# A change to a kernel

A Trainium2 kernel in raw Bass. Each change is traced through the code before it is run; then its result is given, and at the end why.

## The inputs

From the reference program:

~~~python
D_MODEL = 1024
BATCH = 1
SEQ = 256
DEPTH = 2
N_A_LAYERS = DEPTH // 2
N_B_LAYERS = DEPTH - N_A_LAYERS
LRU_WIDTH = 1280
LRU_BLOCK = 256
LRU_HEADS = LRU_WIDTH // LRU_BLOCK
CONV_WIDTH = 4
LRU_C = 8.0
N_HEADS = 8
N_KV_HEADS = 4
HEAD_DIM = 128
KV_GROUP = N_HEADS // N_KV_HEADS
MOBA_BLOCK = 256
MOBA_TOPK = 3
Q_CHUNK = 16
REL_BUCKETS = 32
REL_MAX_DIST = 128
D_FF = -(-8 * D_MODEL // (3 * 256)) * 256
RMS_EPS = 1e-6
NEG_INF = -1e30
PLE_DIM = 256
D_MIX = D_MODEL
MLA_HEADS = 8
MLA_NOPE = 64
MLA_ROPE = 32
MLA_V = 64
Q_LORA = 256
KV_LORA = 128
DIL_HEADS = 8
DIL_HEAD_DIM = 64
DIL_CONFIGS = ((128, 1), (512, 4), (2048, 16))
D_FF_2 = 2816
MACARON = 0.5
ROPE_THETA = 10000.0
EPS = 1e-6
Q_BLOCK = 128
NEG = -1e30
N_NORMS = 8
MLA_WIDTH = MLA_HEADS * MLA_V
DIL_WIDTH = DIL_HEADS * DIL_HEAD_DIM
N_IN = Q_LORA + KV_LORA + MLA_ROPE + 3 * DIL_WIDTH
_drawn_inputs = setup_inputs
def setup_inputs(seed=0):
    out = dict(first_inputs(seed))
    for name, value in second_inputs(seed + 1).items():
        if name != "x":
            out[name + "_2"] = value
    return out
def setup_inputs(seed=0):
    import zlib
    import numpy as np
    out = dict(_drawn_inputs(seed))
    spreads = {}
    factors = {'norm_mix': 8.0,
     'norm_ffn': 6.23,
     'lru_b_gates': 8.0,
     'kv_mod_b': 3.214,
     'kv_norm': 8.0,
     'rel_bias': 3.537,
     'q_norm_2': 8.0,
     'kv_norm_2': 4.403,
     'group_out_norm_2': 3.312}
    for name, (base, spread) in spreads.items():
        noise = np.random.default_rng([zlib.crc32(name.encode()), seed]).standard_normal(out[name].shape)
        drawn = base * np.exp(spread * noise) if base else spread * noise
        out[name] = __import__('jax').numpy.asarray(drawn.astype(out[name].dtype))
    for name, factor in factors.items():
        out[name] = (out[name] * factor).astype(out[name].dtype)
    return out
~~~

## The kernel

This version passes the check below. Parts that the changes do not touch are left out, as marked.

~~~python
import math
from contextlib import ExitStack
import numpy as np
import concourse.bass as bass
from concourse import mybir
F32 = mybir.dt.float32
F32R = mybir.dt.float32r
I32 = mybir.dt.int32
ALU = mybir.AluOpType
ACT = mybir.ActivationFunctionType
P = 128
S = 256
D = 1024
CH = D // P
# ... lines 15 to 17 left out
LCH = LRU // P
LHEADS = 5
HEADS = 8
# ... lines 21 to 23 left out
EPS = 1e-6
# ... lines 25 to 63 left out
def u2(l, k):
    return 4 + 4 * l + k
def ss_at(u):
    return 4 * (u - sum(u > u2(l, 3) for l in range(LAYERS2)))
# ... lines 68 to 94 left out
def build(nc, stream, mods, x_t, x_d, rows_d, cols_d, onehot, rb_t, masks, pos, p_t, out):
    scratch = nc.dram_tensor("bias_rows", (HEADS, P, 512), F32, kind="Internal").ap()
    with ExitStack() as ctx:
        def sb(name, shape, dt=F32):
            return ctx.enter_context(nc.sbuf_tensor(name, shape, dt))
        def sem(name):
            return ctx.enter_context(nc.semaphore(name))
        bank = [ctx.enter_context(nc.psum_tensor(f"bank{i}", [P, 512], F32)) for i in range(8)]
        raw = sb("raw", [P, RING, DINNER])
        w_hi = sb("w_hi", [P, RING, DINNER], F32R)
        w_lo = sb("w_lo", [P, RING, DINNER], F32R)
        x = sb("x", [P, 2, D])
        x_in = x[:, :, :].rearrange("p t d -> p (t d)").rearrange("p (c s) -> p c s", c=CH)
        a_hi = sb("a_hi", [P, LCH, S], F32R)
        a_lo = sb("a_lo", [P, LCH, S], F32R)
        hid_hi = sb("hid_hi", [P, 2, 2, S], F32R)
        hid_lo = sb("hid_lo", [P, 2, 2, S], F32R)
        sq = sb("sq", [P, CH, S])
        rs0 = sb("rs0", [P, S])
        nwt = sb("nwt", [P, S])
# ... lines 115 to 121 stand in the diff
        ones = sb("ones", [P, P])
        ident = sb("ident", [P, P])
        cols = sb("cols", [P, NCOLS])
        modc = sb("modc", [P, MOD_GROUPS * 16])
        cs = sb("cs", [P, CH])
        scale1 = sb("scale1", [P, 5 * CH])
        lam = sb("lam", [P, 8, LCH])
        shared = sb("shared", [P, 4 * 2048])
        mod_raw = shared[:, 0:4096].rearrange("p (r n) -> p r n", r=2)
        mod_acc = shared[:, 4096:8192].rearrange("p (r n) -> p r n", r=2)
        f_tok = shared[:, 0:2048].rearrange("p (t d) -> p t d", t=2)
# ... lines 133 to 137 left out
        work = sb("work", [P, 10752])
# ... lines 139 to 165 left out
        bias = area(7168, HEADS, 384)
# ... lines 167 to 191 left out
        eps = sb("eps", [P, 1])
        warm = sb("warm", [P, 1])
        rb_sb = sb("rb_sb", [32, HEADS])
        def col(name, k):
            return cols[:, COL_AT[name] + k:COL_AT[name] + k + 1]
# ... lines 197 to 205 left out
        hi_ready, lo_ready, slab_done = sem("hi_ready"), sem("lo_ready"), sem("slab_done")
        bank_done = sem("bank_done")
        sq_ready, stat_ready, rs0_ready = sem("sq_ready"), sem("stat_ready"), sem("rs0_ready")
        ss_ready, b_ready, rs_ready = sem("piece_squares_summed"), sem("first_half_mean_ready"), sem("token_rsqrt_ready")
        token_step, r_ready = sem("token_newton"), sem("token_rstd_ready")
# ... lines 211 to 218 left out
        nt_ready, nh_ready, nl_ready = sem("normed_ready"), sem("normed_hi_ready"), sem("normed_lo_ready")
# ... lines 220 to 250 left out
        scan_step, z_ready, zh_ready, zl_ready = sem("scan_step"), sem("z_ready"), sem("z_hi_ready"), sem("z_lo_ready")
        qkv_act, qkv_dve, rope_step = sem("qkv_copied_act"), sem("qkv_copied_dve"), sem("rope_step")
# ... lines 253 to 259 stand in the diff
        ph_ready, pl_ready = sem("p_hi_ready"), sem("p_lo_ready")
        pg_ready = sem("ple_gate_ready")
# ... lines 262 to 267 left out
        def ss(p):
            return stat[:, p:p + 1]
        def half_mean(t):
            return stat[:, 4 + t:5 + t]
        def mean_sq(t):
            return stat[:, 6 + t:7 + t]
        def rs_tok(t):
            return stat[:, 8 + t:9 + t]
        def newt_a(t):
            return stat[:, 10 + t:11 + t]
        def newt_b(t):
            return stat[:, 12 + t:13 + t]
        def r_tok(t):
            return stat[:, 14 + t:15 + t]
# ... lines 282 to 288 stand in the diff
            sp.dma_start(x[:, :, :], x_t.rearrange("(c p) s -> p c s", p=P)).then_inc(s_x, 16)
            sp.wait_ge(mod_step, 9)
# ... lines 291 to 307 left out
        def _(pool):
# ... lines 309 to 314 left out
            nc.gpsimd.memset(eps[:, :], EPS).then_inc(eps_ready, 1)
# ... lines 316 to 342 left out
            def row_load(n):
                if n:
                    pool.wait_ge(f_ready, 4 * n)
                pool.dma_start(grow[:, :], rows_d[n:n + 1, :].to_broadcast([P, D])).then_inc(grow_landed, 16)
# ... lines 347 to 369 left out
            pool.wait_ge(nl_ready, before(APPLY_CHUNKS, A_FFN1) + CH)
            pool.dma_start(pos_i, pos).then_inc(s_late, 16)
            pool.dma_start(fin_row, rows_d[UPDATES:UPDATES + 1, :].to_broadcast([P, D])).then_inc(fin_landed, 16)
# ... lines 373 to 375 left out
            for l in range(LAYERS2):
# ... lines 377 to 379 left out
                for h in range(4):
                    r = slice(32 * rope_slot(h), 32 * rope_slot(h) + 32)
                    ins = nc.gpsimd.tensor_tensor(out=(k_odd if h % 2 else k_even)[r, h // 2::2, :], in0=kr[r, :].unsqueeze(1).to_broadcast([32, 2, S]),
# ... lines 383 to 385 left out
                for h in range(4):
                    r = slice(32 * rope_slot(h), 32 * rope_slot(h) + 32)
                    ins = nc.gpsimd.tensor_tensor(out=q_mla[r, h::4, :], in0=rt_q[r, 0:2, :], in1=rt_q[r, 2:4, :], op=ALU.add)
# ... lines 389 to 394 left out
        def _(pe):
# ... lines 396 to 487 left out
            def ffn(i, b, ap, between):
# ... lines 489 to 496 left out
                def down(j, ready, slot, par, first=False, last=False):
                    pe.wait_ge(lo_ready, ready)
                    pe.wait_ge(hl_ready, j + (f0 + 1))
                    sums_slab(slot, hid_hi[:, par], hid_lo[:, par], first, last).then_inc(slab_done, 1)
# ... lines 501 to 605 left out
            for i in range(LHEADS):
                need_slab(B_LOUT + i)
                pe.wait_ge(zl_ready, i + 1)
                sums_slab(B_LOUT + i, a_hi[:, 2 * i:2 * i + 2], a_lo[:, 2 * i:2 * i + 2], i == 0, i == LHEADS - 1).then_inc(slab_done, 1)
# ... lines 610 to 632 left out
            def queries(i):
# ... lines 634 to 644 left out
            def out_slab(i, pieces=range(4)):
                need_slab(B_O + i)
                pe.wait_ge(o_done, 2 * i + 2)
                return sums_slab(B_O + i, a_hi[:, 2 * i:2 * i + 2], a_lo[:, 2 * i:2 * i + 2], i == 0, i == 3, pieces)
            attention(list(range(HEADS)),
                      lambda k, t: [(q_a[:, k, t * P:(t + 1) * P], k_a[:, k // 2, 0:P * (t + 1)])],
                      lambda k: (lambda kt: v_a[:, kt, (k // 2) * P:(k // 2 + 1) * P], bank[4 + k % 2][:, 0:256], k - 1 if k >= 2 else None),
                      {-1: lambda: queries(3), 0: lambda: pe.wait_ge(qkv_act, 8), HEADS: lambda: out_slab(0, (2, 3))})
# ... lines 653 to 655 left out
            out_slab(0, (1,)).then_inc(slab_done, 1)
            for i in range(1, 4):
                out_slab(i).then_inc(slab_done, 1)
# ... lines 659 to 663 left out
            for l in range(LAYERS2):
# ... lines 665 to 707 left out
                def queries():
                    need_slab(sQ)
                    pe.wait_ge(nl_ready, before(APPLY_CHUNKS, apply2(l, LA_QLAT)) + 2)
                    for k, out in enumerate((bank[3], bank[2], bank[6], bank[7])):
                        if k == 0:
                            pe.wait_ge(qkv_act, c0 + 4)
                        for c in range(2):
                            for m in range(2):
                                mm = product(out[:, m * S:(m + 1) * S], *weights(sQ, c * 1024 + (2 * k + m) * P, P),
                                             a_hi[:, 8 + c, :], a_lo[:, 8 + c, :], start=(c == 0 and m == 0), stop=(c == 1))
# ... lines 718 to 720 left out
                def copied():
                    pe.wait_ge(qkv_act, c0 + 8)
                def mla_ready():
# ... lines 724 to 733 left out
                def pv(k):
                    h = k % HEADS
                    v = v_dil if k < HEADS else v_mla
# ... lines 737 to 743 stand in the diff
                            if t == 1 and c % 2:
                                mm.then_inc(o_turned, 1)
                def out_slab(i, pieces=range(4)):
                    need_slab(base2(l, M_OUT) + i)
                    pe.wait_ge(nl_ready, before(APPLY_CHUNKS, apply2(l, LA_GDIL)) + 2 * i + 2)
# ... lines 749 to 761 stand in the diff
                keep_warm(6)
                turn_x(u2(l, 1), x, residual(u2(l, 1)))
                ffn(3 + 2 * l, base2(l, M_FFN), apply2(l, LA_PRE2), lambda: mean_row(4 * l + 2))
                def embed(*pieces):
                    return sums_slab(base2(l, M_PLE), hid_hi[:, 1], hid_lo[:, 1], True, False, pieces, 0)
                u = u2(l, 2)
# ... lines 768 to 787 left out
        def _(act):
            made = [0]
            def split_to(n):
                for s in range(made[0], min(n, SLABS)):
                    act.wait_ge(landed[s % RING], 16 * (s // RING + 1))
                    if s >= RING:
                        act.wait_ge(slab_done, s - RING + 1)
                    act.copy(w_hi[:, s % RING, :], raw[:, s % RING, :]).then_inc(hi_ready, 1)
                made[0] = max(made[0], min(n, SLABS))
            def squares(n, src, ready):
                for c in range(NORM_CHUNKS[n]):
                    ready(c)
                    act.activation(sq[:, norm_at(n) + c, :], src(c), ACT.Square).then_inc(sq_ready, 1)
            def rsqrt(n, features):
# ... lines 802 to 804 left out
                act.activation(rs0[:, :], bank[stat_bank(n)][:, 0:S], ACT.Abs_reciprocal_sqrt, scale=1.0 / features,
                               bias=eps[:, :]).then_inc(rs0_ready, 1)
            def warm_up():
                act.activation(warm[:, :], eps[:, :], ACT.Abs_reciprocal_sqrt)
            def piece_done(phase, slab, p):
                if p < 3:
# ... lines 811 to 820 stand in the diff
                for b4 in range(4):
                    act.wait_ge(turned, 4 * u + b4 + 1)
                    for m in range(2):
                        act.activation(a_hi[:, 2 * b4 + m, :], bank[4 + b4][:, m * S:(m + 1) * S], ACT.Copy, scale=gain(2 * b4 + m)).then_inc(nh_ready, 1)
            def pre_squares(u):
                for p in range(4):
                    act.wait_ge(x_ready, x_at(u, p) if u > U_FFN1 else 4 * X_FINAL + p + 1)
                    square_into(x[:, p // 2, 512 * (p % 2):512 * (p % 2) + 512], spare[:, p, :], pre_sums[:, p:p + 1]).then_inc(pp_ready, 1)
            def pre_rsqrt(v, row=True):
                act.wait_ge(pv_ready, v + 1)
                act.activation(pre_rs, pre_mean, ACT.Abs_reciprocal_sqrt).then_inc(prs_ready, 1)
# ... lines 832 to 834 left out
            def gain2(l, k):
                return lambda c: col("gains2", 64 * l + CH * k + c)
            def normed_hi(ap, out, shift=None, free=None, at=0, chunks=None):
                for c in chunks or range(APPLY_CHUNKS[ap]):
# ... lines 839 to 845 left out
                    ins.then_inc(nh_ready, 1)
            def x_norm(u, ap, scale, shift):
                warm_up()
                for p in range(4):
                    act.wait_ge(x_ready, x_at(u, p))
                    square_into(x[:, p // 2, 512 * (p % 2):512 * (p % 2) + 512], spare[:, p, :], ss(p)).then_inc(ss_ready, 1)
# ... lines 852 to 859 left out
                if ap == A_KV:
                    for b4 in range(4):
                        act.copy(sq[:, 2 * b4:2 * b4 + 2, :].rearrange("p c s -> p (c s)"), bank[4 + b4][:, :]).then_inc(xc_ready, 1)
            def affine_pair(ap, b4, src, scale, shift, free=None):
                for m in range(2):
                    c = 2 * b4 + m
                    act.activation(affine[:, c, :], src(m), ACT.Identity, scale=scale(c), bias=shift(c)).then_inc(tmp_ready, 1)
                for m in range(2):
# ... lines 868 to 871 left out
                    act.copy(a_hi[:, c, :], affine[:, c, :]).then_inc(nh_ready, 1)
# ... lines 873 to 880 left out
            def ffn(i, b):
                f0 = FJ * i
                def silu(j, par, done):
                    if i >= 2:
                        act.wait_ge(gate_scaled, (j if j is not None else par) + (FJ * (i - 2) + 1))
# ... lines 886 to 930 left out
            act.activation(cs[:, :], cols[:, COL_AT["c"]:COL_AT["c"] + CH], ACT.Silu).then_inc(cs_ready, 1)
# ... lines 932 to 934 left out
            act.activation(lam[:, 1, :], lam[:, 0, :], ACT.Exp, scale=-1.0).then_inc(lam_act, 1)
# ... lines 936 to 945 left out
            for i in range(5):
# ... lines 947 to 957 left out
                for m in range(2):
                    c = 2 * i + m
                    ins = act.activation(xc[:, c, :], sums[:, m * S:(m + 1) * S], ACT.Identity,
                                         scale=col("conv_w", 3 * LCH + c), bias=col("conv_b", c))
# ... lines 962 to 970 left out
            for hd in range(LHEADS):
                act.wait_ge(conv_done, hd + 1)
                act.copy(a_hi[:, 2 * hd:2 * hd + 2, :], xc[:, 2 * hd:2 * hd + 2, :]).then_inc(xch_ready, 1)
            act.wait_ge(s_rows, 16)
            for hd in range(LHEADS):
                for k, dst in enumerate((r_g, i_g)):
# ... lines 977 to 980 left out
                    for m in range(2):
                        c = 2 * hd + m
                        ins = act.activation(dst[:, c, :], bank[(2 * hd + k) % 4][:, m * S:(m + 1) * S], ACT.Sigmoid,
                                             bias=col("b_gates", k * LCH + c))
# ... lines 985 to 997 left out
            for hd in range(LHEADS):
                act.wait_ge(z_ready, hd + 1)
                act.copy(a_hi[:, 2 * hd:2 * hd + 2, :], i_g[:, 2 * hd:2 * hd + 2, :]).then_inc(zh_ready, 1)
# ... lines 1001 to 1018 left out
            for t, n in ((0, P), (1, 256)):
                skew = bass.AP(tensor=scratch.tensor, offset=255 - P * t, ap=[[511, P], [512 * P, HEADS], [1, n]])
                act.dma_start(bias[:, :, P * t:P * t + n], skew).then_inc(s_bias, 16)
            def queries(i):
                act.wait_ge(slab_done, B_Q + i + 1)
                act.activation(q_a[:, 2 * i:2 * i + 2, :], bank[i][:, :].rearrange("p (c s) -> p c s", c=2), ACT.Copy,
                               scale=P ** -0.5).then_inc(qkv_act, 1)
# ... lines 1026 to 1028 left out
            def attention(heads, copy_out=None, at={}, by_token=False):
                n = len(heads)
                def exps(k):
# ... lines 1032 to 1036 left out
                    for t, (lo, hi) in enumerate(((0, P), (P, 384))):
                        total = esum[:, k // HEADS, t, k % HEADS:k % HEADS + 1] if by_token else ssum[:, h % 2, t:t + 1]
                        ins = act.activation(dst[:, h % 2, lo:hi], src[:, h % 2, lo:hi], ACT.Exp, scale=-1.0,
                                             bias=nmax[:, h % 2, t:t + 1], accum_out=total)
# ... lines 1041 to 1047 left out
                for k in range(-2, n + 1):
# ... lines 1049 to 1054 left out
                    if copy_out is not None and k >= 1:
                        copy_out(k - 1)
            def moba_out(h):
                act.wait_ge(pv_done, h + 1)
                act.copy(a_hi[:, h, :], bank[4 + h % 2][:, 0:256]).then_inc(oh_done, 1)
            attention(list(range(HEADS)), moba_out, {0: lambda: queries(3)})
            split_to(B_FFN1 + 2)
            x_norm(U_MOBA, A_FFN1, lambda c: scale1[:, 4 * CH + c:4 * CH + c + 1], lambda c: modcol(G_A1, CH + c))
            split_to(B_FFN1 + 3)
# ... lines 1064 to 1076 stand in the diff
                pre_squares(u)
                split_to(base2(l) + 3)
                pre_rsqrt(4 * l)
# ... lines 1080 to 1084 left out
                u = u2(l, 0)
                post(u, 4 + 3 * l, b - 1)
# ... lines 1087 to 1093 left out
                def values(i):
                    for t in range(2):
                        ins = act.activation(v_dil[:, t, 256 * i:256 * (i + 1)], bank[2 + i][:, 256 * t:256 * (t + 1)], ACT.Copy,
                                             scale=pre_r[:, t:t + 1])
# ... lines 1098 to 1101 left out
                for i in range(4):
# ... lines 1103 to 1109 left out
                    if i == 2:
                        rsqrt(norm2(l, L_QLAT), 256)
                        normed_hi(apply2(l, LA_QLAT), lambda c: a_hi[:, 8 + c, :])
# ... lines 1113 to 1115 left out
                act.wait_ge(rows_zero, 4)
                act.wait_ge(slab_done, b + 7)
                act.wait_ge(rpre_ready, 4 * l + 2)
# ... lines 1119 to 1124 stand in the diff
                        ins = act.copy(dst[r, 2 * k:2 * k + 2, :], bank[1 + k][r, :].rearrange("p (c s) -> p c s", c=2))
                    ins.then_inc(qkv_act, 1)
                act.wait_ge(up_done, UP2 * l + 4)
# ... lines 1128 to 1134 stand in the diff
                        for m in range(2):
# ... lines 1136 to 1164 stand in the diff
                pre_rsqrt(4 * l + 2)
                split_to(bf + 4)
                pre_row_copy(4 * l + 2)
                ffn(3 + 2 * l, bf)
                act.wait_ge(slab_done, bf + 3 * FJ)
                act.copy(hid_hi[:, 1], ptok[:, l]).then_inc(ph_ready, 1)
                split_to(bf + 3 * FJ + 3)
                u = u2(l, 2)
                post(u, 6 + 3 * l, bf + 3 * FJ - 1)
# ... lines 1174 to 1176 left out
                def gated_squares(i):
                    for t in range(2):
                        act.wait_ge(pf_ready, 2 * (4 * l + i) + t + 1)
                        square_into(f_tok[:, t, 256 * i:256 * i + 256], sq[:, 4 * t + i, :], ple_sums[:, 4 * t + i:4 * t + i + 1]).then_inc(pg_free, 1)
                        if i == 3:
                            token_rsqrt(u2(l, 3), t, ple_sums[:, 4 * t + 3:4 * t + 4], (pg_free, 2 * (4 * l + 3) + t + 1))
                split_to(bf + 3 * FJ + 5)
                act.wait_ge(rpre_ready, 4 * l + 4)
                for i in range(4):
# ... lines 1186 to 1188 left out
                    for t in range(2):
                        ins = act.activation(gate_s[:, i % 2, t * S:(t + 1) * S], bank[4 + i][:, t * S:(t + 1) * S], ACT.Sigmoid,
                                             scale=pre_r[:, t:t + 1])
# ... lines 1192 to 1197 left out
        def _(dve):
            made = [0]
            trig = [0]
            def split_to(n):
                for s in range(made[0], min(n, SLABS)):
                    if s in POOL_LOW:
                        continue
                    if s - 1 in POOL_LOW:
                        dve.wait_ge(lo_ready, s)
                    dve.wait_ge(hi_ready, s + 1)
                    dve.tensor_tensor(w_lo[:, s % RING, :], raw[:, s % RING, :], w_hi[:, s % RING, :].bitcast(F32),
                                      ALU.subtract).then_inc(lo_ready, 1)
                made[0] = max(made[0], min(n, SLABS))
            steps = [0]
            def mod(g, kc):
# ... lines 1213 to 1215 left out
                for h in range(2):
# ... lines 1217 to 1222 left out
                    else:
                        dve.wait_ge(mod_step, u - 1)
                        ins = dve.scalar_tensor_tensor(out=acc, in0=mod_slots[slot], scalar=cs[:, kc:kc + 1], in1=acc,
# ... lines 1226 to 1238 left out
            def scale_of(k, g, at, gain):
                dve.wait_ge(modc_ready, g + 1)
                dve.scalar_tensor_tensor(out=scale1[:, CH * k:CH * k + CH], in0=modc[:, 16 * g + at:16 * g + at + CH], scalar=1.0,
                                         in1=cols[:, gain:gain + CH], op0=ALU.add, op1=ALU.mult).then_inc(scale_ready, 1)
            def root(n, features):
# ... lines 1244 to 1246 left out
                dve.scalar_tensor_tensor(out=nwt[:, :], in0=bank[stat_bank(n)][:, 0:S], scalar=EPS * features, in1=nwt[:, :],
# ... lines 1248 to 1255 left out
            def turned_low(ap, gain):
                at = before(APPLY_CHUNKS, ap)
                for c in range(CH):
                    dve.wait_ge(nh_ready, at + (c | 1) + 1)
                    dve.scalar_tensor_tensor(out=a_lo[:, c, :], in0=bank[4 + c // 2][:, (c % 2) * S:(c % 2 + 1) * S], scalar=gain(c),
                                             in1=a_hi[:, c, :].bitcast(F32), op0=ALU.mult, op1=ALU.subtract).then_inc(nl_ready, 1)
            n_tok = [0]
            def tlink(ins):
# ... lines 1264 to 1280 stand in the diff
                n_pv[0] += 1
                ins.then_inc(pv_step, 1)
                dve.wait_ge(pv_step, n_pv[0])
            def pre_root(v, row=True):
                dve.wait_ge(pp_ready, 4 * v + 4)
                plink(dve.tensor_tensor(pre_mean, pre_sums[:, 0:4:2], pre_sums[:, 1:4:2], ALU.add))
                dve.tensor_scalar(pre_mean, pre_mean, 1.0 / D, EPS, ALU.mult, ALU.add).then_inc(pv_ready, 1)
# ... lines 1288 to 1299 left out
            def add_gated(u, slab):
# ... lines 1301 to 1303 left out
                for t in range(2):
                    for h in range(2):
# ... lines 1306 to 1310 left out
                        if h:
                            dve.wait_ge(ss_ready, ss_at(u) + 2 * t + 1)
                            first_mean(u, t, ss(2 * t))
                for t in range(2):
                    dve.wait_ge(ss_ready, ss_at(u) + 2 * t + 2)
                    token_root(u, t, ss(2 * t + 1))
                    for h in range(2):
# ... lines 1318 to 1322 left out
                        else:
                            dve.tensor_scalar(half(f_one, t, h), half(x, t, h), r_tok(t), None, ALU.mult).then_inc(xn_ready, 1)
            def affine_low(ap):
                at = before(APPLY_CHUNKS, ap)
                for c in range(CH):
                    dve.wait_ge(nh_ready, at + c + 1)
                    dve.tensor_tensor(a_lo[:, c, :], affine[:, c, :], a_hi[:, c, :].bitcast(F32), ALU.subtract).then_inc(nl_ready, 1)
            def normed(ap, n, src, gain, hi, lo, shift=None, at=0, ahead=1):
                a0, m = before(APPLY_CHUNKS, ap), APPLY_CHUNKS[ap]
                def low(c):
                    dve.wait_ge(nh_ready, a0 + c + 1)
                    if shift is None:
                        ins = dve.tensor_tensor(lo(c), sq[:, at + c, :], hi(c).bitcast(F32), ALU.subtract)
                    else:
                        ins = dve.scalar_tensor_tensor(out=lo(c), in0=sq[:, at + c, :], scalar=shift(c), in1=hi(c).bitcast(F32),
# ... lines 1338 to 1352 left out
            def bank_sums(phase, b4, slab):
                if b4 < 3:
                    dve.wait_ge(bank_done, 3 * phase + b4 + 1)
                else:
                    dve.wait_ge(slab_done, slab + 1)
# ... lines 1358 to 1511 left out
            for i in range(5):
                s = B_WIN + i
                dve.wait_ge(xbr_ready, i + 1)
                for k in range(3):
                    for m in range(2):
# ... lines 1517 to 1519 left out
                        ins = dve.scalar_tensor_tensor(out=xc[:, c, :], in0=xp[:, i % 2, m, k:k + S], scalar=col("conv_w", k * LCH + c),
# ... lines 1521 to 1551 left out
            def z_low(hd):
                h2 = slice(2 * hd, 2 * hd + 2)
                dve.wait_ge(zh_ready, hd + 1)
                dve.tensor_tensor(a_lo[:, h2, :], i_g[:, h2, :], a_hi[:, h2, :].bitcast(F32), ALU.subtract).then_inc(zl_ready, 1)
# ... lines 1556 to 1639 left out
            def moba_out(h):
                dve.wait_ge(oh_done, h + 1)
                dve.tensor_tensor(a_lo[:, h, :], bank[4 + h % 2][:, 0:256], a_hi[:, h, :].bitcast(F32), ALU.subtract).then_inc(o_done, 1)
            dve.wait_ge(s_bias, 32)
            attention(list(range(HEADS)), lambda k: bias[:, k, :], moba_out, {-1: lambda: split_to(B_Q + 6)})
# ... lines 1645 to 1652 left out
            scale_of(4, G_B1, 0, COL_AT["norm_ffn"] + CH)
            affine_low(A_FFN1)
            split_to(B_FFN1 + 3)
# ... lines 1656 to 1673 stand in the diff
                for h in range(2):
                    dve.scalar_tensor_tensor(out=half(x, t, h), in0=half(src, t, h), scalar=r_tok(t), in1=half(x, t, h),
                                             op0=ALU.mult, op1=ALU.add).then_inc(x_ready, 1)
            def gain2(l, k):
                return lambda c: col("gains2", 64 * l + CH * k + c)
# ... lines 1679 to 1683 left out
            def scaled(out, src, scale, table):
                return rlink(dve.scalar_tensor_tensor(out=out, in0=src, scalar=scale, in1=table, op0=ALU.mult, op1=ALU.mult))
# ... lines 1686 to 1689 left out
            def rope_dilated(dst, g, sums, scale, taken, swaps):
# ... lines 1691 to 1699 left out
                for m in range(2):
                    r = slice(64 * m, 64 * m + 64)
                    ins = dve.tensor_tensor(dst[r, 4 * g + m:4 * g + 4:2, :], rt[r, 0:2, :], rt[r, 2:4, :], ALU.add)
                ins.then_inc(qkv_dve, 1)
            for l in range(LAYERS2):
# ... lines 1705 to 1709 left out
                if l == 0:
                    dve.wait_ge(trig_act, 4)
                    dve.tensor_scalar(rope[:, 1, :], rope[:, 1, :], col("sign_mla", 0), None, ALU.mult).then_inc(rope_ready, 1)
                    dve.tensor_scalar(rope[:, 3, :], rope[:, 3, :], col("sign_dil", 0), None, ALU.mult).then_inc(rope_ready, 1)
# ... lines 1714 to 1750 left out
                def queries():
# ... lines 1752 to 1758 left out
                def outputs(g):
                    h0 = HEADS + 16 * l + 8 * g + 8
                    dve.wait_ge(exp_done, h0)
                    dve.reciprocal(erec[:, g, :, :], esum[:, g, :, :]).then_inc(rs_done, 1)
                    dve.wait_ge(rs_done, HEADS + 2 * l + g + 1)
                    dve.wait_ge(pv_done, h0)
                    for t in range(2):
# ... lines 1766 to 1811 stand in the diff
                split_to(bf + 4)
                ffn(3 + 2 * l, bf)
                dve.wait_ge(ph_ready, l + 1)
                dve.tensor_tensor(hid_lo[:, 1], ptok[:, l], hid_hi[:, 1].bitcast(F32), ALU.subtract).then_inc(pl_ready, 1)
                split_to(bf + 3 * FJ + 2)
                post(u2(l, 2), 6 + 3 * l, bf + 3 * FJ - 1, 0.5)
                turned_low(apply2(l, LA_PREPLE), gain2(l, 6))
                split_to(bf + 3 * FJ + 3)
                pre_root(4 * l + 3, False)
                split_to(bf + 3 * FJ + 5)
                u = u2(l, 3)
                dve.wait_ge(grow_landed, 16 * (u + 1))
                for i in range(4):
                    dve.wait_ge(pg_ready, 4 * l + i + 1)
                    cut = slice(256 * i, 256 * i + 256)
                    for t in range(2):
                        dve.tensor_tensor(f_tok[:, t, cut], bank[2 * t + i // 2][:, (i % 2) * S:(i % 2 + 1) * S], gate_s[:, i % 2, t * S:(t + 1) * S],
                                          ALU.mult).then_inc(pf_ready, 1)
                    dve.wait_ge(pf_ready, 2 * (4 * l + i) + 2)
                    for t in range(2):
                        ins = dve.tensor_tensor(ple_g[:, t, cut], f_tok[:, t, cut], grow[:, cut], ALU.mult)
# ... lines 1833 to 1851 left out
def group_at(g):
    return (512, 0)[g]
# ... lines 1854 to 1977 left out
    for slab in stream_slabs(a):
# ... lines 1979 to 1982 left out
    for n, slab in enumerate(mod_slabs(a)):
# ... lines 1984 to 2003 left out
~~~

## The check

Each version is built for the chip and then run in the instruction-level simulator with its race detector on. The run must end, and the outputs must be finite and agree with the reference within bounds. A version can fail by a data race, a semaphore race, a deadlock, NaN or inf, wrong values, a read of memory that it has not written, or a refusal by the build. The simulator fills memory that was never written with NaN and refuses most reads of bytes that still belong to an earlier tile.

## Change 1, to the kernel above

~~~diff
--- before.py
+++ after.py
@@ -115,7 +115,7 @@
         rstd = sb("rstd", [P, 2, S])
         pre_row = sq[:, 3, :]
         grow = sb("grow", [P, D])
-        stat = sb("stat", [P, 64])
+        stat = sb("stat", [P, 96])
         esum = sb("esum", [P, 2, 2, HEADS])
         erec = sb("erec", [P, 2, 2, HEADS])
         diag = sb("diag", [P, 2, P])
@@ -253,7 +253,8 @@
         qk_done, sc_done, exp_done, rs_done, pn_done = sem("qk_done"), sem("scores_done"), sem("exp_done"), sem("rsum_done"), sem("probs_done")
         tr_done, pt_done, pv_done, o_done, oh_done = sem("probs_turned"), sem("probs_t_done"), sem("pv_done"), sem("o_done"), sem("o_hi_done")
         o_tok_ready, o_squared, o_rs_ready, o_step = sem("outputs_by_token"), sem("outputs_squared"), sem("outputs_rsqrt"), sem("outputs_newton")
-        o_r_ready, o_scaled, o_turned = sem("outputs_rstd"), sem("outputs_normed"), sem("outputs_turned")
+        o_r_ready, o_scaled, o_turned = sem("outputs_rstd"), sem("outputs_scaled"), sem("outputs_turned")
+        o_ratio_ready = sem("outputs_ratio")
         rows_zero, swap_ready = sem("rows_zeroed"), sem("halves_exchanged")
         up_done = sem("latent_up_done")
         trig_step, trig_act, rope_ready = sem("trig_step"), sem("trig_act"), sem("rope_ready")
@@ -282,7 +283,8 @@
         pre_sums, pre_mean, pre_rs, pre_a, pre_b, pre_r = (stat[:, 16:20], stat[:, 20:22], stat[:, 22:24], stat[:, 24:26],
                                                            stat[:, 26:28], stat[:, 28:30])
         ple_sums, ple_part = stat[:, 32:40], stat[:, 40:44]
-        out_sums, out_mean, out_rs, out_a, out_b, out_r = (stat[:, 48 + 2 * i:50 + 2 * i] for i in range(6))
+        out_sums, out_mean, out_rs, out_a, out_b, out_r = (stat[:, 64 + 4 * i:68 + 4 * i] for i in range(6))
+        out_length, out_ratio, out_square = stat[:, 48:50], stat[:, 50:52], stat[:, 52:54]
         @block.sync
         def _(sp):
             sp.dma_start(cols[:, :], cols_d).then_inc(s_cols, 16)
@@ -737,7 +739,10 @@
                     return lambda kt: v[:, kt, h * 64:(h + 1) * 64], lambda t: bank[4 + 2 * (k // HEADS) + t][:, h * 64:(h + 1) * 64]
                 def turn_outputs(g):
                     for t in range(2):
-                        pe.wait_ge(o_scaled, 4 * l + 2 * g + t + 1)
+                        if g:
+                            pe.wait_ge(o_scaled, 2 * l + t + 1)
+                        else:
+                            pe.wait_ge(o_tok_ready, 4 * l + t + 1)
                         for c in range(4):
                             mm = pe.transpose(bank[(4, 0)[g] + c // 2][:, (c % 2) * S + t * P:(c % 2) * S + (t + 1) * P],
                                               f_tok[:, t, group_at(g) + c * P:group_at(g) + (c + 1) * P], ident[:, :])
@@ -749,13 +754,15 @@
                     g = OUT_ORDER[i]
                     return sums_slab(base2(l, M_OUT) + i, a_hi[:, 2 * g:2 * g + 2], a_lo[:, 2 * g:2 * g + 2], i == 0, i == 3, pieces)
                 attention([HEADS + 16 * l + k for k in range(16)], qk, pv,
-                          {-1: queries, 0: copied, HEADS - 3: mla_ready, 15: lambda: turn_outputs(0)}, True)
-                out_slab(0, (0,))
+                          {-1: queries, 0: copied, HEADS - 3: mla_ready, 11: lambda: turn_outputs(0), 16: lambda: out_slab(0, (0,))}, True)
                 pe.wait_ge(nl_ready, before(APPLY_CHUNKS, apply2(l, LA_GDIL)) + 4)
                 out_slab(0, (1,))
+                pe.wait_ge(o_tok_ready, 4 * l + 3)
+                out_slab(0, (2,))
+                pe.wait_ge(o_tok_ready, 4 * l + 4)
+                out_slab(0, (3,)).then_inc(slab_done, 1)
                 out_slab(1, (0, 1))
                 turn_outputs(1)
-                out_slab(0, (2, 3)).then_inc(slab_done, 1)
                 out_slab(1, (2, 3)).then_inc(slab_done, 1)
                 for i in (2, 3):
                     out_slab(i).then_inc(slab_done, 1)
@@ -811,10 +818,10 @@
                     act.wait_ge(bank_done, 3 * phase + p + 1)
                 else:
                     act.wait_ge(slab_done, slab + 1)
-            def token_rsqrt(u, t, last, summed):
+            def token_rsqrt(u, t, last, summed, share=1.0 / D):
                 act.wait_ge(*summed)
                 act.wait_ge(b_ready, 2 * u + t + 1)
-                act.activation(rs_tok(t), last, ACT.Abs_reciprocal_sqrt, scale=1.0 / D, bias=half_mean(t)).then_inc(rs_ready, 1)
+                act.activation(rs_tok(t), last, ACT.Abs_reciprocal_sqrt, scale=share, bias=half_mean(t)).then_inc(rs_ready, 1)
             def square_into(src, spare, to):
                 return act.activation(spare, src, ACT.Square, accum_out=to)
             def turned_hi(u, gain):
@@ -1064,13 +1071,16 @@
             ffn(1, B_FFN1)
             split_to(B_L2 + 2)
             x_norm(U_FFN1, None, None, None)
-            def post(u, phase, slab):
+            def post(u, phase, slab, squared=None):
                 warm_up()
+                if squared is not None:
+                    act.wait_ge(o_step, squared)
                 for p in range(4):
                     piece_done(phase, slab, p)
                     square_into(bank[4 + p][:, :], spare[:, p, :], ss(p)).then_inc(ss_ready, 1)
                     if p % 2:
-                        token_rsqrt(u, p // 2, ss(p), (ss_ready, ss_at(u) + p + 1))
+                        t = p // 2
+                        token_rsqrt(u, t, ss(p), (ss_ready, ss_at(u) + p + 1), 1.0 / D if squared is None else out_square[:, t:t + 1])
             for l in range(LAYERS2):
                 u = u2(l, 0) - 1
                 turned_hi(u, gain2(l, 0))
@@ -1119,6 +1129,7 @@
                 values(0)
                 act.wait_ge(slab_done, b + 8)
                 values(1)
+                split_to(b + 11)
                 for k in range(2):
                     act.wait_ge(up_done, UP2 * l + 2 + k)
                     for r, dst in ((slice(0, 64), k_even), (slice(64, P), k_odd)):
@@ -1128,7 +1139,6 @@
                 act.copy(v_mla[:, 0, :], bank[4][:, :]).then_inc(qkv_act, 1)
                 act.wait_ge(slab_done, b + 9)
                 act.copy(v_mla[:, 1, :], bank[5][:, :]).then_inc(qkv_act, 1)
-                split_to(b + 11)
                 def queries():
                     for k, src in enumerate((bank[3], bank[2])):
                         act.wait_ge(up_done, UP2 * l + 5 + k)
@@ -1136,29 +1146,29 @@
                             ins = act.activation(q_mla[64 * m:64 * m + 64, 4 * k + m:4 * k + 4:2, :],
                                                  src[64 * m:64 * m + 64, :].rearrange("p (c s) -> p c s", c=2), ACT.Copy, scale=96 ** -0.5)
                         ins.then_inc(qkv_act, 1)
-                def outputs_rsqrt(g):
-                    act.wait_ge(o_squared, 4 * l + 2 * g + 2)
-                    act.activation(out_rs, out_sums, ACT.Abs_reciprocal_sqrt, scale=1.0 / 512, bias=eps[:, :]).then_inc(o_rs_ready, 1)
-                def outputs_hi(g):
-                    for b2 in range(2):
-                        act.wait_ge(o_turned, 4 * l + 2 * g + b2 + 1)
-                        for m in range(2):
-                            c = (4, 0)[g] + 2 * b2 + m
-                            act.activation(a_hi[:, c, :], bank[(4, 0)[g] + b2][:, m * S:(m + 1) * S], ACT.Copy,
-                                           scale=col("group2", CH * l + c)).then_inc(nh_ready, 1)
+                def outputs_hi(g, *chunks):
+                    for i in chunks:
+                        act.wait_ge(o_turned, 4 * l + 2 * g + i // 2 + 1)
+                        c = (4, 0)[g] + i
+                        act.activation(a_hi[:, c, :], bank[(4, 0)[g] + i // 2][:, (i % 2) * S:(i % 2 + 1) * S], ACT.Copy,
+                                       scale=col("group2", CH * l + c)).then_inc(nh_ready, 1)
                 attention([HEADS + 16 * l + k for k in range(16)], None,
-                          {-1: lambda: split_to(b + 12), 0: queries, 14: lambda: outputs_rsqrt(0)}, True)
-                outputs_hi(0)
+                          {-1: queries, 11: lambda: outputs_hi(0, 0), 12: lambda: outputs_hi(0, 1), 13: lambda: outputs_hi(0, 2),
+                           14: lambda: outputs_hi(0, 3)}, True)
+                split_to(b + 12)
+                warm_up()
                 for t in range(2):
                     act.wait_ge(o_tok_ready, 4 * l + 2 + t + 1)
-                    square_into(f_tok[:, t, 0:512], sq[:, 2 * t:2 * t + 2, :].rearrange("p c s -> p (c s)"), out_sums[:, t:t + 1]).then_inc(o_squared, 1)
-                outputs_rsqrt(1)
+                    square_into(f_tok[:, t, 0:512], sq[:, 2 * t:2 * t + 2, :].rearrange("p c s -> p (c s)"),
+                                out_sums[:, 2 + t:3 + t]).then_inc(o_squared, 1)
+                act.wait_ge(o_squared, 4 * l + 4)
+                act.activation(out_rs, out_sums, ACT.Abs_reciprocal_sqrt, scale=1.0 / 512, bias=eps[:, :]).then_inc(o_rs_ready, 1)
+                outputs_hi(1, 0, 1, 2, 3)
                 split_to(b + 13)
-                outputs_hi(1)
                 bf = base2(l, M_FFN)
                 split_to(bf + 2)
                 u = u2(l, 1)
-                post(u, 5 + 3 * l, bf - 1)
+                post(u, 5 + 3 * l, bf - 1, 5 * (l + 1))
                 turned_hi(u, gain2(l, 4))
                 pre_squares(u)
                 split_to(bf + 3)
@@ -1264,17 +1274,20 @@
                 n_tok[0] += 1
                 ins.then_inc(token_step, 1)
                 return n_tok[0]
-            def first_mean(u, t, first):
-                dve.tensor_scalar(half_mean(t), first, 1.0 / D, EPS, ALU.mult, ALU.add).then_inc(b_ready, 1)
-            def token_root(u, t, last):
+            def first_mean(u, t, first, share=1.0 / D):
+                dve.tensor_scalar(half_mean(t), first, share, EPS, ALU.mult, ALU.add).then_inc(b_ready, 1)
+            def token_root(u, t, last, share=1.0 / D, factor=None):
                 dve.wait_ge(b_ready, 2 * u + t + 1)
-                n_mean = tlink(dve.tensor_scalar(mean_sq(t), last, 1.0 / D, half_mean(t), ALU.mult, ALU.add))
+                n_mean = tlink(dve.tensor_scalar(mean_sq(t), last, share, half_mean(t), ALU.mult, ALU.add))
                 dve.wait_ge(rs_ready, 2 * u + t + 1)
                 n = tlink(dve.scalar_tensor_tensor(out=newt_a(t), in0=rs_tok(t), scalar=-0.5, in1=rs_tok(t), op0=ALU.mult, op1=ALU.mult))
                 dve.wait_ge(token_step, n)
                 n = tlink(dve.tensor_scalar(newt_b(t), mean_sq(t), newt_a(t), 1.5, ALU.mult, ALU.add))
                 dve.wait_ge(token_step, n)
-                dve.tensor_tensor(r_tok(t), newt_b(t), rs_tok(t), ALU.mult).then_inc(r_ready, 1)
+                if factor is None:
+                    dve.tensor_tensor(r_tok(t), newt_b(t), rs_tok(t), ALU.mult).then_inc(r_ready, 1)
+                else:
+                    dve.scalar_tensor_tensor(out=r_tok(t), in0=newt_b(t), scalar=factor, in1=rs_tok(t), op0=ALU.mult, op1=ALU.mult).then_inc(r_ready, 1)
                 dve.wait_ge(r_ready, 2 * u + t + 1)
             n_pv = [0]
             def plink(ins):
@@ -1656,18 +1669,21 @@
             ffn(1, B_FFN1)
             split_to(B_L2 + 2)
             add_gated(U_FFN1, B_FFN1 + 3 * FJ - 1)
-            def post(u, phase, slab, half_of):
+            def post(u, phase, slab, half_of, squared=None):
                 dve.wait_ge(grow_landed, 16 * (u + 1))
+                if squared is not None:
+                    dve.wait_ge(o_step, squared)
                 for t in range(2):
+                    share = 1.0 / D if squared is None else out_square[:, t:t + 1]
                     for h in range(2):
                         p = 2 * t + h
                         bank_sums(phase, p, slab)
                         dve.wait_ge(ss_ready, ss_at(u) + p + 1)
                         if h == 0:
-                            first_mean(u, t, ss(2 * t))
+                            first_mean(u, t, ss(2 * t), share)
                         dve.scalar_tensor_tensor(out=half(f_tok, t, h), in0=bank[4 + p][:, :], scalar=half_of, in1=grow[:, 512 * h:512 * h + 512],
                                                  op0=ALU.mult, op1=ALU.mult).then_inc(f_ready, 1)
-                    token_root(u, t, ss(2 * t + 1))
+                    token_root(u, t, ss(2 * t + 1), share, None if squared is None else out_r[:, t:t + 1])
                     dve.wait_ge(f_ready, 4 * u + 2 * t + 2)
                     add_scaled(t, f_tok)
             def add_scaled(t, src):
@@ -1766,46 +1782,51 @@
                         dve.tensor_tensor(f_tok[:, t, group_at(g):group_at(g) + 512].rearrange("p (h e) -> p h e", h=HEADS),
                                           bank[4 + 2 * g + t][:, :].rearrange("p (h e) -> p h e", h=HEADS),
                                           erec[:, g, t, :].unsqueeze(2).to_broadcast([P, HEADS, 64]), ALU.mult).then_inc(o_tok_ready, 1)
-                def dilated_squares():
-                    for t in range(2):
-                        v = f_tok[:, t, 512:1024]
-                        dve.wait_ge(o_tok_ready, 4 * l + t + 1)
-                        dve.tensor_tensor_reduce(sq[:, 4 + 2 * t:6 + 2 * t, :].rearrange("p c s -> p (c s)"), v, v, 1.0, 0.0,
-                                                 ALU.mult, ALU.add, out_sums[:, t:t + 1]).then_inc(o_squared, 1)
-                def outputs_normed(g):
-                    dve.wait_ge(o_squared, 4 * l + 2 * g + 2)
-                    n = 3 * (2 * l + g)
+                def dilated_squares(t):
+                    v = f_tok[:, t, 512:1024]
+                    dve.wait_ge(o_tok_ready, 4 * l + t + 1)
+                    dve.tensor_tensor_reduce(sq[:, 4 + 2 * t:6 + 2 * t, :].rearrange("p c s -> p (c s)"), v, v, 1.0, 0.0,
+                                             ALU.mult, ALU.add, out_sums[:, t:t + 1]).then_inc(o_squared, 1)
+                def outputs_ratio():
+                    dve.wait_ge(o_squared, 4 * l + 4)
+                    n = 5 * l
                     dve.tensor_scalar(out_mean, out_sums, 1.0 / 512, EPS, ALU.mult, ALU.add).then_inc(o_step, 1)
-                    dve.wait_ge(o_rs_ready, 2 * l + g + 1)
+                    dve.wait_ge(o_rs_ready, l + 1)
                     dve.scalar_tensor_tensor(out=out_a, in0=out_rs, scalar=-0.5, in1=out_rs, op0=ALU.mult, op1=ALU.mult).then_inc(o_step, 1)
                     dve.wait_ge(o_step, n + 2)
                     dve.tensor_tensor(out_b, out_a, out_mean, ALU.mult).then_inc(o_step, 1)
                     dve.wait_ge(o_step, n + 3)
                     dve.scalar_tensor_tensor(out=out_r, in0=out_b, scalar=1.5, in1=out_rs, op0=ALU.add, op1=ALU.mult).then_inc(o_r_ready, 1)
-                    dve.wait_ge(o_r_ready, 2 * l + g + 1)
+                    dve.wait_ge(o_r_ready, l + 1)
+                    dve.tensor_tensor(out_length, out_mean[:, 0:2], out_r[:, 0:2], ALU.mult).then_inc(o_step, 1)
+                    dve.scalar_tensor_tensor(out=out_square, in0=out_r[:, 0:2], scalar=1.0 / D, in1=out_r[:, 0:2],
+                                             op0=ALU.mult, op1=ALU.mult).then_inc(o_step, 1)
+                    dve.wait_ge(o_step, n + 4)
+                    dve.tensor_tensor(out_ratio, out_length, out_r[:, 2:4], ALU.mult).then_inc(o_ratio_ready, 1)
+                    dve.wait_ge(o_ratio_ready, l + 1)
                     for t in range(2):
-                        v = f_tok[:, t, group_at(g):group_at(g) + 512]
-                        dve.wait_ge(o_tok_ready, 4 * l + 2 * g + t + 1)
-                        dve.tensor_scalar(v, v, out_r[:, t:t + 1], None, ALU.mult).then_inc(o_scaled, 1)
-                def outputs_lo(g):
+                        v = f_tok[:, t, 0:512]
+                        dve.wait_ge(o_tok_ready, 4 * l + 2 + t + 1)
+                        dve.tensor_scalar(v, v, out_ratio[:, t:t + 1], None, ALU.mult).then_inc(o_scaled, 1)
+                def outputs_lo(g, *chunks):
                     at = before(APPLY_CHUNKS, apply2(l, (LA_GDIL, LA_GMLA)[g]))
-                    for i in range(4):
+                    for i in chunks:
                         c = (4, 0)[g] + i
                         dve.wait_ge(nh_ready, at + (i | 1) + 1)
                         dve.scalar_tensor_tensor(out=a_lo[:, c, :], in0=bank[(4, 0)[g] + i // 2][:, (i % 2) * S:(i % 2 + 1) * S],
                                                  scalar=col("group2", CH * l + c), in1=a_hi[:, c, :].bitcast(F32),
                                                  op0=ALU.mult, op1=ALU.subtract).then_inc(nl_ready, 1)
                 attention([HEADS + 16 * l + k for k in range(16)], lambda k: mask[:, 1 if k < HEADS else 0, :], None,
-                          {-1: lambda: split_to(b + 11), 0: lambda: split_to(b + 12), 1: queries, 9: lambda: outputs(0), 11: dilated_squares}, True)
-                outputs_normed(0)
-                outputs_lo(0)
+                          {-1: lambda: split_to(b + 11), 1: queries, 9: lambda: outputs(0), 10: lambda: dilated_squares(0),
+                           11: lambda: dilated_squares(1), 13: lambda: outputs_lo(0, 0, 1), 15: lambda: outputs_lo(0, 2, 3)}, True)
                 outputs(1)
-                outputs_normed(1)
+                split_to(b + 12)
+                outputs_ratio()
+                outputs_lo(1, 0, 1, 2, 3)
                 split_to(b + 13)
-                outputs_lo(1)
                 bf = base2(l, M_FFN)
                 split_to(bf + 2)
-                post(u2(l, 1), 5 + 3 * l, bf - 1, 1.0)
+                post(u2(l, 1), 5 + 3 * l, bf - 1, 1.0, 5 * (l + 1))
                 turned_low(apply2(l, LA_PRE2), gain2(l, 4))
                 split_to(bf + 3)
                 pre_root(4 * l + 2)
~~~

### Trace

1. Hunks in order.
- `stat` grows from 64 to 96 columns.
- Semaphore `o_ratio_ready` is added, and `o_scaled` is given a new name string.
- Six `out_*` slices become four wide at columns 64 to 87. `out_length`, `out_ratio` and `out_square` take columns 48 to 53.
- PE `turn_outputs(0)` now waits on `o_tok_ready` and moves from hook 15 to hook 11. Pieces of `out_slab(0)` are issued separately, piece 0 at hook 16.
- ACT `token_rsqrt` and `post` take a share and `squared`. `split_to(b + 11)` moves earlier and `queries` moves to hook -1. `outputs_hi(0, ...)` goes one chunk at a time at hooks 11 to 14, with one rsqrt per layer.
- DVE `first_mean`, `token_root` and `post` take a share and a factor. `outputs_ratio` replaces `outputs_normed`. Squares run at hooks 10 and 11, lows at 13 and 15.

2. Columns. i = 0 gives 64:68 and i = 5 gives 84:88, inside 96. Columns 48:54 are disjoint from `pre_*` (16 to 29), `ple_*` (32 to 43) and the token columns (up to 15). Growth is 128 bytes per partition; the total cannot be formed from the printed lines.

3. Is the arithmetic still the same function? Let rd and rm be the group factors. The dilated half goes in unscaled, and the MLA half is multiplied by `out_ratio` = mean_d · rd · rm, which is rm/rd, since mean_d · rd = 1/rd. The projection is therefore y/rd. The post norm uses share rd²/D, so sum · share + EPS is mean(y²) + EPS, and `factor=out_r[:, t:t + 1]` restores rd. The gain `group2` is still applied in both `outputs_hi` and `outputs_lo`. `out_sums[:, 0:2]` comes from DVE and `2:4` from ACT, matching `out_r[:, 0:2]` and `out_r[:, 2:4]`. The values agree.

4. Counts of `o_step`: mean, a, b, length, square make five per layer. For l = 0 the waits are 2, 3, 4; for l = 1, n = 5 and they are 7, 8, 9. The wait at n + 4 covers `out_length`, and `post` waits for 5 or 10, which covers `out_square`. All increments are from DVE, whose queue the Trainium skill's TensorE page treats as strict FIFO, while the VectorE page still asks for a semaphore on a same-engine read after write. Each such read has one: `out_r` has `o_r_ready` l + 1 and `out_ratio` has `o_ratio_ready` l + 1. `out_mean` is covered by the n + 2 wait before `out_b`.

5. `o_squared`: DVE adds two at hooks 10 and 11, then ACT adds two, and both readers wait for 4l + 4, the full total. `o_rs_ready` is one per layer, wait l + 1. `o_scaled` is two per layer, PE waits 2l + t + 1, giving 1, 2 and then 3, 4. These agree.

6. Operand rules. `scale=share` on ACT is a [P, 1] fp32 operand beside pointer bias `half_mean(t)`; the ScalarE page allows both. `tensor_scalar(mean_sq(t), last, share, half_mean(t), ...)` has two pointer scalars, both fp32. The `scalar_tensor_tensor` with `factor` is legal too, all of it in SBUF.

7. Banks of `turn_outputs(0)`. Dilated PV results lie in `bank[4 + t]`, and `outputs(0)` reads bank 4 for t = 0 and bank 5 for t = 1. PE t = 0 waits only for `o_tok_ready` 4l + 1, and then c = 2, 3 write `bank[4 + c // 2]` = bank 5. Can DVE still be reading bank 5 for t = 1? The old `o_scaled` wait stood behind both reads; the new one does not by itself. What remains is the attention loop. DVE issues both reads at hook 9, while PE transposes at hook 11, two heads later. Any PE wait ahead of hook 11 on a DVE increment issued after hook 9 (scores of a later head) orders the t = 1 read first, by DVE's FIFO. The PE and DVE attention bodies are left out, so this is not closed by a printed line; the two-iteration distance makes such a wait likely.

8. Bank use afterwards. `o_turned` rises on t = 1, c = 1 (bank 4 complete) and c = 3 (bank 5 complete). ACT chunks 0, 1 wait for 4l + 1 and chunks 2, 3 for 4l + 2. DVE lows wait for `nh_ready` at (i | 1) + 1, so ACT has left the bank. Piece 0 of `out_slab(0)` waits for `nl_ready` +2, set by DVE hook 15's predecessor at 13, so bank 4 is free. Piece 1 waits for +4, bank 5. Pieces 2 and 3 take banks 6 and 7, which `outputs(1)` reads; the waits 4l + 3 and 4l + 4 are exactly those reads. `out_slab(1)` waits for +4 itself.

9. Are `a_hi` chunks 4 to 7 still read when ACT writes them at hook 11? The projections from them were issued before PE's hook -1, and ACT waits for transposes behind them in PE order. The `f_tok` halves 512:1024 and 0:512 are disjoint between groups, and the dilated half is no longer rewritten in place, so squares and transposes may read it together.

10. Deadlock. PE hook 11 needs DVE hook 9, which needs `pv_done` of head 7, behind PE. ACT hook 11 needs PE hook 11, DVE 13 needs ACT 12, DVE 15 needs ACT 14, and PE 16 needs DVE 13. Each crossing goes to an equal or earlier index. The equal ones are ACT 11 on PE 11 and ACT -1 (`queries`) on PE -1; they hold if ACT's exps of that trip come before the hook or PE does not need them. That order is left out. `outputs_hi` at 11 and `queries` at -1 share the shape. Hook 16 exists on PE, since `HEADS` is a working key with eight heads.

11. Ring. `act.wait_ge(slab_done, s - RING + 1)`: the passing code split slab b + 11 at hook -1; RING is taken as 3. With 3, the moved `split_to(b + 11)` needs `slab_done` b + 8, already awaited before `values(1)`. Slab b + 11 needs b + 9, awaited before attention. Slab b + 12 needs `slab_done` b + 10, given by PE's `queries` at hook -1; slab b + 13 needs b + 11, given by `out_slab(0, (3,)).then_inc`, whose waits are on `outputs(1)`, before DVE's own splits. Slabs b + 9 and b + 10 are split by both engines before hook 16. No cycle.

12. Weighing. Values, counters, operands and ring close. The riskiest access is PE's write to bank 5 at t = 0, c = 2 beside DVE's read for t = 1; the nearest closing facts are hook 9 against hook 11 and DVE's FIFO, with the closing wait in unseen lines. A same-index wait cycle on ACT is the next risk. The forecast is a pass, with a bank 5 race as the main alternative.

Verdict before the run: it passes the check (chance of passing: 77 in 100).

### Result

The version failed with a data race.

~~~text
PsumBankConflict: PSUM bank conflict (core 0): PE WRITE(bank5) and the earlier DVE READ(bank5) both use PSUM bank 5, partitions 0-31, and nothing orders them: the earlier instruction is DVE instruction #831 and engine PE is only synchronized with DVE instructions through #830.
Prior Instruction I-12001 : DVE TensorTensor out=[dt.float32@shared_set+1536:[[8192, 128], [1, 512]]] in=[dt.float32@bank5_set:[[512, 128], [1, 512]], dt.float32@erec_set+8:[[32, 128], [1, 8], [0, 64]]] op=AluOpType.mult  update:S[outputs_by_token]++1
Current Instruction I-4751 :  PE Matmult out=[dt.float32@bank5_set:[[512, 128], [1, 128]]] in=[dt.float32@ident_set:[[128, 128], [1, 128]], dt.float32@shared_set+768:[[8192, 128], [1, 128]]] start_tensor_calc=True stop_tensor_calc=True is_transpose=True tile_size=(128, 128) tile_position=(0, 0) 
~~~

## Trying a fix

Step 7 named this fault. DVE instruction #831 is the t = 1 read of bank 5 in `outputs(0)` (`shared_set+1536`, `erec_set+8`); I-4751 is the t = 0, c = 2 transpose (`shared_set+768`). PE's `4 * l + t + 1` reaches only #830. Both reads must be awaited first.

~~~diff
--- before.py
+++ after.py
@@ -743,5 +743,5 @@
                             pe.wait_ge(o_scaled, 2 * l + t + 1)
                         else:
-                            pe.wait_ge(o_tok_ready, 4 * l + t + 1)
+                            pe.wait_ge(o_tok_ready, 4 * l + 2)
                         for c in range(4):
                             mm = pe.transpose(bank[(4, 0)[g] + c // 2][:, (c % 2) * S + t * P:(c % 2) * S + (t + 1) * P],
~~~

A count of `4 * l + 2` is reached only after both reads of `outputs(0)`, so banks 4 and 5 are free before the first transpose. DVE issues both at hook 9 with no PE work between them, so no new wait cycle appears. The later waits `4 * l + 3` and `4 * l + 4` already match banks 6 and 7. The remaining risk is a second fault further on, in the ring, the left-out attention bodies or the share arithmetic. Chance of passing: 87 in 100.

The patched version passed the check.

The pass confirms that PE now follows both reads of `outputs(0)`, which cures the fault; the patched version was not run on a chip. The try says "Both reads must be awaited first", but at t = 0 only c = 2 and 3 write bank 5. The patch gives up overlap of c = 0 and 1, in bank 4, with the t = 1 read. A wait before c = 2 would suffice.

## Why change 1 failed

The target bank follows c, while the wait follows t. In the kernel before the change, DVE raised `o_scaled` only after both multiplies of `outputs(0)`.

The rule is in the message and in the Trainium skill's PSUM page: two engines on one bank and quadrant must be ordered. A TensorE write meeting a VectorE read raises `PSUM_COLLISION` and can spoil the read. The transpose could also overwrite unread sums. A chip would be exposed to both; how often they would happen was not measured.

The trace in hindsight. Step 7 found the exact pair, then talked it away: "the two-iteration distance makes such a wait likely". Hook numbers count each engine's own loop and order nothing between engines. The step leaned on some other wait in left-out lines, and the message shows none. The printed wait was too low for bank 5 at t = 0, and the diff removed the stronger `o_scaled` wait. That should have stood as the finding.

Step 12 repeated the error by counting "hook 9 against hook 11 and DVE's FIFO" as closing facts. DVE's FIFO orders the two reads with each other; it does not make PE wait for the second.

Step 10's possible cycle at an equal index did not occur: the patched version has the same hooks and passed. The recount of `o_step`, `o_squared` and the column ranges holds.

To carry over. When a wait per token replaces a later one that covered both tokens, list every PSUM bank written after each wait, and check that the awaited count, or another wait that can be named, covers the last read of each bank by another engine; distance in loop trips on two engines is not an order.
